# Earlier first input projection with the RMS row folded into it, regrouped matmul passes, and reordered MLP and tail steps

A Trainium2 kernel in Tile, reviewed for correctness before it was run.

## The reference

~~~python
import math
import jax, jax.numpy as jnp
from jax import lax
import numpy as np
D_MODEL = 1024
BATCH = 1
SEQ = 256
DEPTH = 1
D_MIX = D_MODEL
N_MIXERS = 4
GROUP_W = D_MIX // N_MIXERS
CONF_KERNEL = 31
CONF_GROUPS = 4
GN_EPS = 1e-5
SCONV_KERNEL = 3
ATT_HEADS = 4
HEAD_DIM = GROUP_W // ATT_HEADS
MOBA_BLOCK = 256
MOBA_TOP_K = 3
Q_BLOCK = 128
LRU_BLOCKS = 4
LRU_BLOCK_W = GROUP_W // LRU_BLOCKS
LRU_CONV = 4
LRU_C = 8.0
D_FF = 4 * D_MODEL
RMS_EPS = 1e-6
CONF_COLS = 2 * GROUP_W
SC_COLS = 3 * GROUP_W
ATT_COLS = 3 * GROUP_W
LRU_COLS = 2 * GROUP_W
IN_COLS = CONF_COLS + SC_COLS + ATT_COLS + LRU_COLS
kernel_name = "hybrid_parallel_groups_moba_rglru_conv"
def rms_norm(x, g):
    xf = x.astype(jnp.float32)
    y = xf * lax.rsqrt(jnp.mean(xf * xf, axis=-1, keepdims=True) + RMS_EPS)
    return (y * g.astype(jnp.float32)).astype(x.dtype)
def causal_depthwise_conv(x, w):
    k_w, c = w.shape
    return lax.conv_general_dilated(
        x, w[:, None, :].astype(x.dtype), window_strides=(1,), padding=[(k_w - 1, 0)],
        dimension_numbers=("NWC", "WIO", "NWC"), feature_group_count=c)
def group_norm_channels(x, g, b):
    bsz, s, c = x.shape
    xf = x.astype(jnp.float32).reshape(bsz, s, CONF_GROUPS, c // CONF_GROUPS)
    mu = jnp.mean(xf, axis=-1, keepdims=True)
    var = jnp.mean(jnp.square(xf - mu), axis=-1, keepdims=True)
    y = ((xf - mu) * lax.rsqrt(var + GN_EPS)).reshape(bsz, s, c)
    return (y * g.astype(jnp.float32) + b.astype(jnp.float32)).astype(x.dtype)
def conformer_conv_mixer(u, dw_w, dw_b, gn_g, gn_b):
    val, gate = jnp.split(u, 2, axis=-1)
    z = val * jax.nn.sigmoid(gate)
    z = causal_depthwise_conv(z, dw_w) + dw_b
    z = group_norm_channels(z, gn_g, gn_b)
    return jax.nn.silu(z)
def short_conv_mixer(u, conv_w):
    b_gate, c_gate, xs = jnp.split(u, 3, axis=-1)
    return b_gate * causal_depthwise_conv(c_gate * xs, conv_w)
def block_diag(x, w, b):
    bsz, s, c = x.shape
    xg = x.reshape(bsz, s, LRU_BLOCKS, LRU_BLOCK_W)
    return jnp.einsum("bsgi,gij->bsgj", xg, w).reshape(bsz, s, c) + b
def rglru_mixer(u, conv_w, conv_b, wa, ba, wx, bx, lam):
    xr, gate = jnp.split(u, 2, axis=-1)
    xc = causal_depthwise_conv(xr, conv_w) + conv_b
    r = jax.nn.sigmoid(block_diag(xc, wa, ba).astype(jnp.float32))
    i = jax.nn.sigmoid(block_diag(xc, wx, bx).astype(jnp.float32))
    log_a = -LRU_C * r * jax.nn.softplus(-lam.astype(jnp.float32))
    a = jnp.exp(log_a)
    mult = jnp.sqrt(-jnp.expm1(2.0 * log_a))
    bterm = mult * (i * xc.astype(jnp.float32))
    def combine(e1, e2):
        a1, b1 = e1
        a2, b2 = e2
        return a1 * a2, a2 * b1 + b2
    _, h = lax.associative_scan(combine, (a, bterm), axis=1)
    return (h * jax.nn.gelu(gate.astype(jnp.float32))).astype(u.dtype)
def moba_attention(u):
    bsz, s, _ = u.shape
    q, k, v = jnp.split(u.astype(jnp.float32), 3, axis=-1)
    q = q.reshape(bsz, s, ATT_HEADS, HEAD_DIM).transpose(0, 2, 1, 3) * (HEAD_DIM ** -0.5)
    k = k.reshape(bsz, s, ATT_HEADS, HEAD_DIM)
    v = v.reshape(bsz, s, ATT_HEADS, HEAD_DIM)
    nb = -(-s // MOBA_BLOCK)
    pad = nb * MOBA_BLOCK - s
    kp = jnp.pad(k, ((0, 0), (0, pad), (0, 0), (0, 0)))
    vp = jnp.pad(v, ((0, 0), (0, pad), (0, 0), (0, 0)))
    kb = kp.reshape(bsz, nb, MOBA_BLOCK, ATT_HEADS, HEAD_DIM).transpose(0, 3, 1, 2, 4)
    vb = vp.reshape(bsz, nb, MOBA_BLOCK, ATT_HEADS, HEAD_DIM).transpose(0, 3, 1, 2, 4)
    slopes = 2.0 ** (-8.0 * jnp.arange(1, ATT_HEADS + 1, dtype=jnp.float32) / ATT_HEADS)
    kmean = jnp.mean(kb, axis=3)
    gate = jnp.einsum("bhsd,bhnd->bhsn", q, kmean)
    q_blk = jnp.arange(s) // MOBA_BLOCK
    past = jnp.arange(nb)[None, :] < q_blk[:, None]
    gate = jnp.where(past, gate, -jnp.inf)
    topk = max(min(MOBA_TOP_K, nb - 1), 1)
    _, idx = lax.top_k(gate, topk)
    nq = s // Q_BLOCK
    q_c = q.reshape(bsz, ATT_HEADS, nq, Q_BLOCK, HEAD_DIM).transpose(0, 2, 1, 3, 4)
    q_c = q_c.reshape(bsz * nq, ATT_HEADS, Q_BLOCK, HEAD_DIM)
    i_c = idx.reshape(bsz, ATT_HEADS, nq, Q_BLOCK, topk).transpose(0, 2, 1, 3, 4)
    i_c = i_c.reshape(bsz * nq, ATT_HEADS, Q_BLOCK, topk)
    b_ids = jnp.repeat(jnp.arange(bsz), nq)
    n_ids = jnp.tile(jnp.arange(nq), bsz)
    hh = jnp.arange(ATT_HEADS)[:, None, None]
    offs = jnp.arange(MOBA_BLOCK)
    def one_block(args):
        qc, ic, b, n = args
        kbb = kb[b]
        vbb = vb[b]
        t = n * Q_BLOCK + jnp.arange(Q_BLOCK)
        own = (n * Q_BLOCK) // MOBA_BLOCK
        k_own = kbb[:, own]
        v_own = vbb[:, own]
        s_pos = own * MOBA_BLOCK + offs
        d_own = (t[:, None] - s_pos[None, :]).astype(jnp.float32)
        s_own = jnp.einsum("hqd,hkd->hqk", qc, k_own) - slopes[:, None, None] * d_own
        s_own = jnp.where(d_own >= 0, s_own, -jnp.inf)
        kg = kbb[hh, ic]
        vg = vbb[hh, ic]
        sel_pos = ic[..., None] * MOBA_BLOCK + offs
        d_sel = (t[None, :, None, None] - sel_pos).astype(jnp.float32)
        s_sel = jnp.einsum("hqd,hqjkd->hqjk", qc, kg) - slopes[:, None, None, None] * d_sel
        s_sel = jnp.where((ic < own)[..., None], s_sel, -jnp.inf)
        scores = jnp.concatenate([s_sel.reshape(ATT_HEADS, Q_BLOCK, topk * MOBA_BLOCK), s_own], axis=-1)
        p = jax.nn.softmax(scores, axis=-1)
        p_sel = p[..., : topk * MOBA_BLOCK].reshape(ATT_HEADS, Q_BLOCK, topk, MOBA_BLOCK)
        p_own = p[..., topk * MOBA_BLOCK:]
        return (jnp.einsum("hqjk,hqjkd->hqd", p_sel, vg)
                + jnp.einsum("hqk,hkd->hqd", p_own, v_own))
    out = lax.map(one_block, (q_c, i_c, b_ids, n_ids))
    out = out.reshape(bsz, nq, ATT_HEADS, Q_BLOCK, HEAD_DIM).transpose(0, 1, 3, 2, 4)
    return out.reshape(bsz, s, GROUP_W).astype(u.dtype)
def setup_inputs(seed: int = 0) -> dict:
    key = jax.random.key(seed)
    ks = jax.random.split(key, 24)
    f32 = jnp.float32
    def nrm(k, shape, scale):
        return jax.random.normal(k, shape, f32) * scale
    def gain(k, shape):
        return 1.0 + 0.05 * jax.random.normal(k, shape, f32)
    u = jax.random.uniform(ks[20], (DEPTH, GROUP_W), f32, 0.9, 0.999)
    base = u ** (1.0 / LRU_C)
    lru_lam = jnp.log(base) - jnp.log1p(-base)
    return {
        "x": jax.random.normal(ks[0], (BATCH, SEQ, D_MODEL), f32),
        "pre_mix_g": gain(ks[1], (DEPTH, D_MODEL)),
        "w_in": nrm(ks[2], (DEPTH, D_MODEL, IN_COLS), D_MODEL ** -0.5),
        "conf_dw_w": nrm(ks[3], (DEPTH, CONF_KERNEL, GROUP_W), CONF_KERNEL ** -0.5),
        "conf_dw_b": nrm(ks[4], (DEPTH, GROUP_W), 0.02),
        "conf_gn_g": gain(ks[5], (DEPTH, GROUP_W)),
        "conf_gn_b": nrm(ks[6], (DEPTH, GROUP_W), 0.02),
        "sconv_w": nrm(ks[7], (DEPTH, SCONV_KERNEL, GROUP_W), SCONV_KERNEL ** -0.5),
        "lru_conv_w": nrm(ks[8], (DEPTH, LRU_CONV, GROUP_W), LRU_CONV ** -0.5),
        "lru_conv_b": nrm(ks[9], (DEPTH, GROUP_W), 0.02),
        "lru_wa": nrm(ks[10], (DEPTH, LRU_BLOCKS, LRU_BLOCK_W, LRU_BLOCK_W), LRU_BLOCK_W ** -0.5),
        "lru_ba": nrm(ks[11], (DEPTH, GROUP_W), 0.02),
        "lru_wx": nrm(ks[12], (DEPTH, LRU_BLOCKS, LRU_BLOCK_W, LRU_BLOCK_W), LRU_BLOCK_W ** -0.5),
        "lru_bx": nrm(ks[13], (DEPTH, GROUP_W), 0.02),
        "lru_lam": lru_lam,
        "w_out": nrm(ks[14], (DEPTH, D_MIX, D_MODEL), D_MIX ** -0.5),
        "post_mix_g": gain(ks[15], (DEPTH, D_MODEL)),
        "pre_mlp_g": gain(ks[16], (DEPTH, D_MODEL)),
        "mlp_w1": nrm(ks[17], (DEPTH, D_MODEL, D_FF), D_MODEL ** -0.5),
        "mlp_w2": nrm(ks[18], (DEPTH, D_FF, D_MODEL), D_FF ** -0.5),
        "post_mlp_g": gain(ks[19], (DEPTH, D_MODEL)),
    }
def reference(x, pre_mix_g, w_in, conf_dw_w, conf_dw_b, conf_gn_g, conf_gn_b, sconv_w,
              lru_conv_w, lru_conv_b, lru_wa, lru_ba, lru_wx, lru_bx, lru_lam, w_out,
              post_mix_g, pre_mlp_g, mlp_w1, mlp_w2, post_mlp_g):
    splits = [CONF_COLS, CONF_COLS + SC_COLS, CONF_COLS + SC_COLS + ATT_COLS]
    for l in range(DEPTH):
        h = rms_norm(x, pre_mix_g[l])
        u = h @ w_in[l]
        u_conf, u_sc, u_att, u_lru = jnp.split(u, splits, axis=-1)
        y_a = conformer_conv_mixer(u_conf, conf_dw_w[l], conf_dw_b[l], conf_gn_g[l], conf_gn_b[l])
        y_b = short_conv_mixer(u_sc, sconv_w[l])
        y_c = moba_attention(u_att)
        y_d = rglru_mixer(u_lru, lru_conv_w[l], lru_conv_b[l], lru_wa[l], lru_ba[l],
                          lru_wx[l], lru_bx[l], lru_lam[l])
        y = jnp.concatenate([y_a, y_b, y_c, y_d], axis=-1) @ w_out[l]
        x = x + rms_norm(y, post_mix_g[l])
        h = rms_norm(x, pre_mlp_g[l])
        m = jnp.square(jax.nn.relu(h @ mlp_w1[l])) @ mlp_w2[l]
        x = x + rms_norm(m, post_mlp_g[l])
    return x
_drawn_inputs = setup_inputs
def setup_inputs(seed=0):
    import zlib
    import numpy as np
    out = dict(_drawn_inputs(seed))
    spreads = {}
    factors = {'conf_dw_b': 3.614, 'conf_gn_b': 7.267, 'lru_ba': 59.076, 'lru_bx': 35.296}
    for name, (base, spread) in spreads.items():
        noise = np.random.default_rng([zlib.crc32(name.encode()), seed]).standard_normal(out[name].shape)
        drawn = base * np.exp(spread * noise) if base else spread * noise
        out[name] = __import__('jax').numpy.asarray(drawn.astype(out[name].dtype))
    for name, factor in factors.items():
        out[name] = (out[name] * factor).astype(out[name].dtype)
    return out
~~~

## The kernel before

This version passed the check below.

Parts that the change does not touch are left out, as marked.

~~~python
from collections import deque
from contextlib import ExitStack
import concourse.bass as bass
import concourse.tile as tile
from concourse import mybir
from concourse.masks import make_identity
from concourse._compat import with_exitstack
F32 = mybir.dt.float32
F32R = mybir.dt.float32r
BF16 = mybir.dt.bfloat16
AF = mybir.ActivationFunctionType
ALU = mybir.AluOpType
AX = mybir.AxisListType
PSUM = bass.MemoryType.PSUM
P = 128
S = 256
D = 1024
KT = D // P
NW = 2048
WARM = 12
RMS_EPS = 1e-6
GN_EPS = 1e-5
CK, SK, LK = 31, 3, 4
HEADS = 4
HD = 64
SLOPES = [2.0 ** (-8.0 * (h + 1) / HEADS) for h in range(HEADS)]
C_CW, C_CB, C_GG, C_GB, C_SW = 0, 31, 32, 33, 34
C_LW, C_LB, C_BA, C_BX, C_LAM = 37, 41, 42, 43, 44
NPAR = 45
C_PRE = 2 * NPAR
C_MLP = C_PRE + KT
PCOLS = C_MLP + KT
HEAD = (("x0", "w0"), ("x1", "w1"), ("x2", "x3", "w2"), ("x4", "x5", "w3"), ("x6", "x7", "w4"), ("w5", "w6"), ("w7",))
HOFF = {b: PCOLS + i * S for i, b in enumerate(sum(HEAD, ()))}
HCOLS = PCOLS + 2 * KT * S
# ... lines 36 to 45 left out
def hybrid_layer(ctx, tc, x, head, win, wout, w1, w2, gates, rows, out):
    nc = tc.nc
    V, A, G, T, Q = (InOrder(tc, e) for e in (nc.vector, nc.scalar, nc.gpsimd, nc.tensor, nc.sync))
    cst = ctx.enter_context(tc.tile_pool(name="cst", bufs=1))
    wts = ctx.enter_context(tc.tile_pool(name="wts", bufs=4))
    big = ctx.enter_context(tc.tile_pool(name="big", bufs=1))
    few = ctx.enter_context(tc.tile_pool(name="few", bufs=2))
    wk_ctx = tc.tile_pool(name="wk", bufs=1)
    wk = wk_ctx.__enter__()
    pacc = ctx.enter_context(tc.tile_pool(name="pacc", bufs=1, space=PSUM))
    turn = {"mm": 0, "sm": 0}
    def pbank(tag, name):
        return pacc.tile([P, 512], F32, tag=tag, name=name)
    def in_turn(kind, name):
        turn[kind] += 1
        return pbank(f"{kind}{turn[kind] % 2}", name)
    def sm(name):
        return in_turn("sm", name)
    def mm(name):
# ... lines 65 to 73 left out
    def new_raw(n):
        k = seq[n]
        raw[k] = wts.tile([P, NW], F32, tag="raw", name=f"raw_{k[0]}{k[1]}")
        return raw[k], src[k[0]][k[1]]
    def load(n, parts=1):
        if n < len(seq):
            w, d = new_raw(n)
            for i in range(parts):
                c = slice(i * NW // parts, (i + 1) * NW // parts)
                Q.dma_start(w[:, c], d[:, c])
    def part(i, parts):
        return slice(i * NW // parts, (i + 1) * NW // parts)
    def split_hi(n, i=0, parts=1):
        if n < len(seq):
            k = seq[n]
            if i == 0:
                hi[k] = wts.tile([P, NW], F32R, tag="hi", name=f"hi_{k[0]}{k[1]}")
            c = part(i, parts)
            A.activation(hi[k][:, c], raw[k][:, c], AF.Copy)
    def split_lo(n, i=0, parts=1):
        if n < len(seq):
            k = seq[n]
            if i == 0:
                lo[k] = wts.tile([P, NW], F32R, tag="lo", name=f"lo_{k[0]}{k[1]}", bufs=3)
            c = part(i, parts)
            V.tensor_tensor(lo[k][:, c], raw[k][:, c], hi[k][:, c].bitcast(F32), op=ALU.subtract)
    def split(n, parts=1):
        for i in range(parts):
            split_hi(n, i, parts)
            split_lo(n, i, parts)
    prm = cst.tile([P, PCOLS], F32, name="prm")
    hd = big.tile([P, HCOLS], F32, tag="yy", name="hd")
    xs = [cst.tile([P, D], F32, name=f"x{t}") for t in range(2)]
    gw = wk.tile([P, 4, P], F32, name="gw")
# ... lines 108 to 112 left out
    def hb(b):
        return hd[:, HOFF[b]:HOFF[b] + S]
    def xpair(k):
        a, b = HOFF[f"x{k}"], HOFF[f"x{k + 1}"] - HOFF[f"x{k}"]
        return hd[:, a:a + 2 * b].rearrange("p (k c) -> p k c", c=b)[:, :, :S]
    load(1, 2)
    load(2, 2)
    load(3)
    warm = cst.tile([P, 256], BF16, name="warm")
# ... lines 122 to 125 left out
    def pc(t, c, n=1):
        return prm[:, t * NPAR + c:t * NPAR + c + n]
    eps_r = cst.tile([P, 1], F32, name="eps_r")
    G.memset(eps_r, RMS_EPS)
    eps_g = cst.tile([P, 1], F32, name="eps_g")
    G.memset(eps_g, GN_EPS)
    ones = cst.tile([P, 1], F32, name="ones")
    G.memset(ones, 1.0)
    ident = cst.tile([P, P], F32, name="ident")
    G.memset(ident, 1.0)
    G.affine_select(out=ident, in_=ident, pattern=[[-1, P]], compare_op=ALU.is_equal, fill=0.0, base=0,
                    channel_multiplier=1)
    hF = wts.tile([P, KT, S], F32, tag="hi", name="hF")
    hT = big.tile([P, KT, S], F32R, tag="hT", name="hT")
    hL = big.tile([P, KT, S], F32R, tag="hL", name="hL")
    sq = [wk.tile([P, 2, 2, S], F32, name="sq", tag=t) for t in ("sqx", "pTs")]
    sq = [q[:, i] for q in sq for i in range(2)]
    def bank(b, name):
        return mm(name) if b < 0 else pacc.tile([P, 512], F32, tag=f"acc{b}", name=name)
    pu0 = [bank(b, f"pu0_{j}") for j, b in enumerate((-1, 0))]
    def native(k):
        for j in range(2):
            T.matmul(pu0[j][:, :S], hb(f"w{k}")[:, j * P:(j + 1) * P], hF[:, k, :], start=(k == 0), stop=(k == KT - 1))
    lam = hd[:, C_LAM:C_LAM + NPAR + 1:NPAR]
    spn = cst.tile([P, 2], F32, name="spn")
    spp = cst.tile([P, 2], F32, name="spp")
    nl = wk.tile([P, 2], F32, name="nl")
    ab = wk.tile([P, 2], F32, name="ab")
    e = wk.tile([P, 2], F32, name="e")
    sr = wk.tile([P, 2], F32, name="sr")
    s2 = wk.tile([P, 2], F32, name="s2")
    q = wk.tile([P, 2], F32, name="q_")
    A.preload_act_table(AF.Exp)
    def hf(k):
        V.tensor_scalar(hF[:, k, :], hb(f"x{k}"), hd[:, C_PRE + k:C_PRE + k + 1], None, op0=ALU.mult)
    def square(k):
        A.activation(sq[k // 2], xpair(k), AF.Square)
    def add(a, b):
        V.tensor_tensor(a, a, b, op=ALU.add)
    def h_hi(k):
        A.activation(hT[:, k:k + 2, :], hF[:, k:k + 2, :], AF.Copy)
    def h_lo(k):
        V.tensor_tensor(hL[:, k:k + 2, :], hF[:, k:k + 2, :], hT[:, k:k + 2, :].bitcast(F32), op=ALU.subtract)
    hf(0)
    hf(1)
    V.tensor_scalar(nl, lam, -1.0, None, op0=ALU.mult)
    square(0)
    h_hi(0)
    hf(2)
    V.tensor_tensor(ab, nl, lam, op=ALU.max)
    A.activation(e, ab, AF.Exp, scale=-1.0)
    G.tensor_copy(prm, hd[:, :PCOLS])
    hf(3)
# ... lines 179 to 182 left out
    h_hi(2)
    hf(5)
    add(sq[0], sq[2])
    square(6)
    A.preload_act_table(AF.Sqrt)
    hf(6)
    hf(7)
    add(sq[0], sq[3])
    V.tensor_scalar(sr, e, 2.0, None, op0=ALU.add)
    add(sq[0][:, 0], sq[0][:, 1])
    V.reciprocal(sr, sr)
    h_hi(4)
    h_hi(6)
    h_lo(0)
    h_lo(2)
    for k in range(5):
        native(k)
    R1 = cst.tile([P, S], F32, name="R1")
    R2 = cst.tile([P, S], F32, name="R2")
    rstd = cst.tile([P, 2], F32, name="rstd")
    pss = sm("pss")
    for t in range(2):
        T.matmul(pss[:, t:t + 1], sq[0][:, 0, t * P:(t + 1) * P], ones, start=True, stop=True)
    A.activation(rstd, pss[:, 0:2], AF.Sqrt, bias=eps_r, scale=1.0 / D)
    V.reciprocal(rstd, rstd)
    h_lo(4)
    native(5)
    pr = sm("pR")
    for t in range(2):
        T.transpose(pr[:, t * P:(t + 1) * P], rstd[:, t:t + 1].to_broadcast([P, P]), ident)
    native(6)
    native(7)
    zpad = wk.tile([P, 2, CK - 1 + S], F32, name="zpad")
    G.memset(zpad[:, :, :CK - 1], 0.0)
    xpad = wk.tile([P, 2, LK - 1 + S], F32, name="xpad")
    G.memset(xpad[:, :, :LK - 1], 0.0)
    cpad = wk.tile([P, 2, SK - 1 + S], F32, name="cpad")
    G.memset(cpad[:, :, :SK - 1], 0.0)
    identb = cst.tile([P, P], BF16, name="identb")
    G.tensor_copy(identb, ident)
    bones = cst.tile([P, P], F32, name="bones")
    G.memset(bones, 0.0)
    G.memset(bones[0:64, 0:64], 1.0 / 64)
    G.memset(bones[64:128, 64:128], 1.0 / 64)
    bone2 = cst.tile([P, 2], F32, name="bone2")
    G.memset(bone2, 0.0)
    G.memset(bone2[0:64, 0:1], 1.0 / 64)
    G.memset(bone2[64:128, 1:2], 1.0 / 64)
    dist = wk.tile([P, S], F32, name="dist")
# ... lines 232 to 234 left out
    alibi = wk.tile([P, HEADS, S], BF16, name="alibi")
    vaug = wk.tile([P, 2, HEADS, HD + 1], F32, name="vaug")
# ... lines 237 to 240 left out
    for n in (15, 13, 11, 9, 7, 5, 3, 1):
        G.tensor_tensor(q, q, s2, op=ALU.mult)
        G.tensor_scalar(q, q, 1.0 / n, None, op0=ALU.add)
    G.tensor_tensor(q, q, sr, op=ALU.mult)
    G.tensor_scalar(q, q, 2.0, None, op0=ALU.mult)
    G.tensor_scalar(nl, nl, 0.0, None, op0=ALU.max)
    G.tensor_tensor(q, q, nl, op=ALU.add)
    G.tensor_scalar(spn, q, -8.0, None, op0=ALU.mult)
    G.tensor_scalar(spp, q, 4.0, None, op0=ALU.mult)
    yy = big.tile([P, 2, KT, S], F32R, tag="yy", name="yy")
    yT, yL = yy[:, 0], yy[:, 1]
    st = {}
    def f3(name, bufs=1, tag=None):
        return wk.tile([P, 2, S], F32, name=name, tag=tag or name, bufs=bufs)
    def y_hi_(k, yf):
        A.activation(yT[:, k:k + 2, :], yf, AF.Copy)
    def y_lo_(k, yf):
        V.tensor_tensor(yL[:, k:k + 2, :], yf, yT[:, k:k + 2, :].bitcast(F32), op=ALU.subtract)
    def two(pu):
        return pu.rearrange("p (j t) -> p j t", j=2)
    def proj(n, between=None):
        c = seq[n][1]
        pu = mm(f"pu{c}")
        H, L = hi["in", c], lo["in", c]
        for j in range(2):
            if j and between:
                between()
            o = pu[:, j * S:(j + 1) * S]
            for k in range(KT):
                ws = slice(j * 1024 + k * P, j * 1024 + (k + 1) * P)
                T.matmul(o, H[:, ws], hT[:, k, :], start=(k == 0), stop=False)
                T.matmul(o, H[:, ws], hL[:, k, :], start=False, stop=False)
                T.matmul(o, L[:, ws], hT[:, k, :], start=False, stop=(k == KT - 1))
        return two(pu)
    def proj_v(n):
        c = seq[n][1]
        pu = mm(f"pu{c}")
        H = hi["in", c].rearrange("p (j k n) -> p k j n", j=2, k=KT)
        L = lo["in", c].rearrange("p (j k n) -> p k j n", j=2, k=KT)
        for t in range(2):
            o = pu[:, t * S:(t + 1) * S]
            for k in range(KT):
                a, b = hT[:, k, t * P:(t + 1) * P], hL[:, k, t * P:(t + 1) * P]
                T.matmul(o, a, H[:, k], start=(k == 0), stop=False)
                T.matmul(o, a, L[:, k], start=False, stop=False)
                T.matmul(o, b, H[:, k], start=False, stop=(k == KT - 1))
        return two(pu)
    cacc = f3("cacc")
    taps = [deque((j, t) for j in range(1, CK)) for t in range(2)]
    def tap(j, t):
        V.scalar_tensor_tensor(cacc[:, t, :], zpad[:, t, j:j + S], pc(t, C_CW + j), cacc[:, t, :],
                               op0=ALU.mult, op1=ALU.add)
    def run_taps(n, t=None):
        c = t if t is not None else int(len(taps[1]) > len(taps[0]))
        for _ in range(n):
            c = c if taps[c] else 1 - c
            if taps[c]:
                tap(*taps[c].popleft())
            c = c if t is not None else 1 - c
    def conf_gate(t):
        g = st["cg", t] = wk.tile([P, S], F32, name="cg", tag="la")
        V.tensor_tensor(g, pu[t][0], R1, op=ALU.mult)
        s = st["sig", t] = wk.tile([P, S], F32, name="sig", tag="lt")
        A.activation(s, g, AF.Sigmoid)
    def conf_val(t):
        g = st["cg", t]
        V.tensor_tensor(g, pu[t][1], R1, op=ALU.mult)
        V.tensor_tensor(zpad[:, t, CK - 1:], g, st["sig", t], op=ALU.mult)
        A.activation(cacc[:, t, :], zpad[:, t, 0:S], AF.Identity, scale=pc(t, C_CW), bias=pc(t, C_CB))
    def gn_mean():
        pm = sm("pm")
        for t in range(2):
            T.matmul(pm[:, t * S:(t + 1) * S], bones, cacc[:, t, :], start=True, stop=True)
# ... lines 314 to 317 left out
    def gn_var():
        pv = sm("pvar")
        for t in range(2):
            for i in range(2):
                c = (2 * t + i) * 2
                T.matmul(pv[:, c:c + 2], st["zsq"][:, t, i * P:(i + 1) * P], bone2, start=True, stop=True)
        rs = st["rs"] = wk.tile([P, 8], F32, name="rs")
        A.activation(rs, pv[:, 0:8], AF.Sqrt, bias=eps_g)
        V.reciprocal(rs, rs)
        rx = st["rx"] = f3("rx", tag="ig").rearrange("p j t -> p (j t)")
        A.activation(rx.rearrange("p (c n) -> p c n", n=64), rs.unsqueeze(2).to_broadcast([P, 8, 64]), AF.Copy)
        A.preload_act_table(AF.Silu)
    def gn_out():
        pr = sm("prs")
        for c in range(4):
            T.transpose(pr[:, c * P:(c + 1) * P], st["rx"][:, c * P:(c + 1) * P], ident)
        zc = st["zc"]
        y = st["cy"] = f3("yf", bufs=2)
        for t in range(2):
            V.tensor_tensor(zc[:, t, :], zc[:, t, :], pr[:, t * S:(t + 1) * S], op=ALU.mult)
            for o in (yT, y):
                A.activation(o[:, t, :], zc[:, t, :], AF.Silu, scale=pc(t, C_GG), bias=pc(t, C_GB))
        A.preload_act_table(AF.Sqrt)
    def gn_lo():
        y = st["cy"]
        for t in range(2):
            split_lo(13, t, 2)
            V.tensor_tensor(yL[:, t, :], y[:, t, :], yT[:, t, :].bitcast(F32), op=ALU.subtract)
    def scaled(o, pu, r=None):
        V.tensor_tensor(o, pu, (R1 if r is None else r)[:, None, :].to_broadcast([P, 2, S]), op=ALU.mult)
    def lru_conv(pu):
# ... lines 349 to 373 left out
    def lru_scan():
# ... lines 375 to 384 left out
        V.tensor_tensor(st["ly"], h, st["ge"], op=ALU.mult)
    def evac(name, pu, tag=None, r=None):
        st[name] = f3(name, tag=tag)
        scaled(st[name], pu, r)
# ... lines 389 to 392 left out
    def att_scores():
        q, k = st["q"], st["k"]
        st["p"] = wk.tile([P, HEADS, 3 * P], F32, name="prob", tag="sqx")
        st["ps"] = []
        for i in range(2):
            n = (i + 1) * P
            ps = [sm("psc") if i == 0 else pacc.tile([P, 512], F32, tag=f"acc{o}", name="psc1") for o in range(2)]
            ps = [x_[:, :2 * n].rearrange("p (h s) -> p h s", s=n) for x_ in ps]
            for j in range(2):
# ... lines 402 to 405 left out
                for o in range(2):
                    T.matmul(ps[o][:, j, :], identb, alibi[:, 2 * j + o, S - n:S], start=False, stop=True)
            st["ps"].append(ps)
    def att_softmax():
        p = st["p"]
        mx = wk.tile([P, 8], F32, name="mx")
        mn = wk.tile([P, 8], F32, name="mn")
        for i in range(2):
# ... lines 414 to 416 left out
            run_taps(1)
            V.tensor_scalar(mn[:, 4 * i:4 * i + 4], mx[:, 4 * i:4 * i + 4], -0.125, None, op0=ALU.mult)
            for o in range(2):
                for j in range(2):
                    c = 4 * i + 2 * o + j
                    A.activation(p[:, 2 * j + o, (P if i else 0):(3 * P if i else P)], ps[o][:, j, :], AF.Exp,
                                 scale=0.125, bias=mn[:, c:c + 1])
    def att_ptrans():
        p = st["p"]
        pT = st["pT"] = wk.tile([P, 3, HEADS, P], F32, name="pTs", tag="pTs")
        for b in range(3):
            pt = sm("ptp") if b < 2 else bank(2, "ptp2")
            for h in range(HEADS):
                T.transpose(pt[:, h * P:(h + 1) * P], p[:, h, b * P:(b + 1) * P], ident)
            A.activation(pT[:, b], pt.rearrange("p (h q) -> p h q", h=HEADS), AF.Copy)
    def att_pv():
        pT, v = st["pT"], vaug
        ao = st["ao"] = wk.tile([P, 2, HEADS, HD], F32, name="ao")
        rc = wk.tile([P, 2, HEADS, 1], F32, name="rc")
        for i in range(2):
            po = sm("po")[:, 0:HEADS * (HD + 1)].rearrange("p (h d) -> p h d", h=HEADS)
            for h in range(HEADS):
                for b in range(i + 1):
                    T.matmul(po[:, h, :], pT[:, i + b, h, :], v[:, b, h, :], start=(b == 0), stop=(b == i))
            V.reciprocal(rc[:, i], po[:, :, HD:HD + 1])
            for h in range(HEADS):
                A.activation(ao[:, i, h, :], po[:, h, 0:HD], AF.Copy, scale=rc[:, i, h, :])
    def att_out():
        pt = sm("pao")
        for t in range(2):
            for i in range(2):
                T.transpose(pt[:, t * S + i * P:t * S + (i + 1) * P], st["ao"][:, i, 2 * t:2 * t + 2, :], ident)
        y_hi_(4, two(pt))
        run_taps(4)
        y_lo_(4, two(pt))
    def sc_conv(pu):
        V.tensor_tensor(cpad[:, :, SK - 1:], pu, st["sc_c"], op=ALU.mult)
        acc = st["sacc"] = f3("sacc", tag="k")
        for t in range(2):
            A.activation(acc[:, t, :], cpad[:, t, 0:S], AF.Copy, scale=pc(t, C_SW))
        run_taps(3)
        split_lo(11)
        for j in range(1, SK):
            for t in range(2):
                V.scalar_tensor_tensor(acc[:, t, :], cpad[:, t, j:j + S], pc(t, C_SW + j), acc[:, t, :],
                                       op0=ALU.mult, op1=ALU.add)
    gr = []
    def grow(i):
        g = cst.tile([P, D], F32, name=f"grow{i}")
        Q.dma_start(g, rows[i:i + 1, :].to_broadcast([P, D]))
        gr.append(g)
    pu = {}
    load(4)
    split_hi(1, 0, 2)
    A.activation(R1, pr[:, :S], AF.Copy)
    split_lo(1, 0, 2)
    h_lo(6)
    split_hi(1, 1, 2)
    A.preload_act_table(AF.Sigmoid)
    A.activation(R2, R1, AF.Square)
    pu[0] = [p_[:, :S] for p_ in pu0]
    conf_gate(0)
    split_lo(1, 1, 2)
    pu[1] = proj(1)
    pu[1] = [pu[1][:, t] for t in range(2)]
    split_hi(2, 0, 2)
    conf_val(0)
    split_hi(2, 1, 2)
    split_lo(2, 0, 2)
    run_taps(2, 0)
    split_lo(2, 1, 2)
    split_hi(3)
    pu[2] = proj(2)
    conf_gate(1)
    run_taps(1, 0)
    split_lo(3)
    split_hi(4)
    conf_val(1)
    load(5)
    Q.dma_start(gw, gates)
    run_taps(2, 0)
    run_taps(1)
    for h in range(HEADS):
        G.tensor_scalar(alibi[:, h, :], dist, 8.0 * SLOPES[h], None, op0=ALU.mult)
    pu[3] = proj(3)
    load(6)
    lru_conv(pu[2])
    split_lo(4)
    split_hi(5)
    lru_taps()
    pu[4] = proj(4)
    evac("q", pu[3])
    load(7)
    split_lo(5)
    split_hi(6)
    run_taps(10)
    lru_gates()
# ... lines 514 to 520 left out
    run_taps(6)
    split_hi(7)
    att_scores()
    lru_exp()
    split_lo(7)
    run_taps(3)
    pu[6] = proj(6)
    load(11)
    att_v(pu[5])
    split_hi(8)
    split_hi(9)
    att_softmax()
    split_lo(8)
    pu[7] = proj(7)
    A.activation(st["lt"], st["lt"], AF.Sqrt)
    evac("ge", pu[6])
    A.activation(st["ge"], st["ge"], AF.Gelu_apprx_tanh)
    A.preload_act_table(AF.Sqrt)
    att_ptrans()
    run_taps(2)
    lru_scan()
    Q.dma_start(xs[0], x[0:P, :])
    Q.dma_start(xs[1], x[P:, :])
    pu[8] = proj(8)
    split_lo(9)
    evac("sc_c", pu[7], tag="q", r=R2)
# ... lines 547 to 562 left out
    acc = [[pacc.tile([P, 512], F32, tag=f"acc{2 * t + h}", name=f"acc{t}{h}") for h in range(2)] for t in range(2)]
    def half(h):
        return slice(h * 512, (h + 1) * 512)
    def wide(name, c, a_hi, a_lo, t, o, cs, first, last):
        H, L = hi[name, c], lo[name, c]
# ... lines 568 to 603 left out
    h2 = big.tile([P, KT, S], F32R, tag="hT", name="h2T")
    h2L = big.tile([P, KT, S], F32R, tag="hL", name="h2L")
    x1 = xs
    q2 = [cst.tile([P, 1], F32, name=f"q2_{t}") for t in range(2)]
    us = [wk.tile([P, D], F32, name=f"u{t}", tag=("sqx", "pTs")[t]) for t in range(2)]
    sss = [few.tile([P, 2], F32, name="ss2") for t in range(2)]
    def row_u(t, h, g, u):
        V.tensor_tensor(u[:, half(h)], acc[t][h], g[:, half(h)], op=ALU.mult)
    def row_sq(t, h, ss):
        scr = few.tile([P, D], BF16, name="scr", bufs=1)
# ... lines 614 to 616 left out
    def row_rstd(ss):
        r = few.tile([P, 1], F32, name="r")
# ... lines 619 to 639 left out
    def h2_lo(t, h):
        for b in range(4):
# ... lines 642 to 644 left out
            V.scalar_tensor_tensor(h2L[o], i, g, h2[o].bitcast(F32), op0=ALU.mult, op1=ALU.subtract)
    def x1_out(t, h, r, parts=1):
        for i in range(parts):
            c = slice(h * 512 + i * 512 // parts, h * 512 + (i + 1) * 512 // parts)
            V.scalar_tensor_tensor(x1[t][:, c], us[t][:, c], r, x1[t][:, c], op0=ALU.mult, op1=ALU.add)
    pz = []
    def up0(t, k, which):
        H, L = hi["w1", 0], lo["w1", 0]
        ws = slice(k * S, (k + 1) * S)
        for i in which:
            T.matmul(pz[0][:, t * S:(t + 1) * S], (h2, h2, h2L)[i][:, k, t * P:(t + 1) * P], (H, L, H)[i][:, ws],
                     start=(k == 0 and i == 0), stop=(k == KT - 1 and i == 2))
    for n in (12, 13):
        for h in range(2):
# ... lines 659 to 670 left out
    mix(12, 1, 1)
    split_hi(15, 0, 2)
    split_hi(15, 1, 2)
    split_lo(15, 0, 2)
    h2_trans(0, 0)
# ... lines 676 to 684 left out
    mix(13, 1, 1)
    pz.append(bank(0, "pz"))
    for k in range(6):
        up0(0, k, (0, 1, 2))
# ... lines 689 to 700 left out
    h2_trans(1, 1)
    h2_hi(1, 1)
    h2_lo(1, 1)
    split_lo(15, 1, 2)
    for k in range(KT // 2):
        up0(1, k, (2,))
    for k in range(KT // 2, KT):
        up0(1, k, (0, 1))
    for k in range(KT // 2, KT):
        up0(1, k, (2,))
    load(17)
    grow(1)
    wk_ctx.__exit__(None, None, None)
    wk = ctx.enter_context(tc.tile_pool(name="wk2", bufs=2))
    FORMS = 13
    SEVEN = (2, 3, 4, 5, 6, 8, 9, 10, 11, 12)
    BLOCK = {(0, 0): 0, (1, 1): 1, (1, 0): 2, (0, 1): 3}
    B = 512
    mf, mh, ml, th, tl = {}, {}, {}, {}, {}
    def up(c, between=None):
        pu = pbank("mm0", f"pm{c}")
        H, L = hi["w1", c], lo["w1", c]
        for j in range(2):
            if j and between:
                between()
            o = pu[:, j * S:(j + 1) * S]
            for i, (w, h) in enumerate(((H, h2), (H, h2L), (L, h2))):
                for k in range(KT):
                    ws = slice(k * S + j * P, k * S + (j + 1) * P)
                    T.matmul(o, w[:, ws], h[:, k, :], start=(i == 0 and k == 0), stop=(i == 2 and k == KT - 1))
        return pu
    def relu2(c, pu):
        r = wk.tile([P, 512], F32, name="mr", bufs=1)
        A.activation(r, pu, AF.Relu)
        m = mf[c] = wk.tile([P, 8 * P], F32, name="mf", bufs=2)
        A.activation(m[:, :512], r, AF.Square)
    def mblocks(c, i, n=1):
        return mf[c][:, i * P:(i + n) * P]
    def act_sums(c):
        if c not in SEVEN and c < FORMS:
            pairs = mf[c][:, :4 * P].rearrange("p (i t n) -> p i t n", t=2, n=P)
            V.tensor_tensor(mblocks(c, 4, 2).rearrange("p (i n) -> p i n", n=P), pairs[:, :, 1], pairs[:, :, 0],
                            op=ALU.subtract)
        elif c < FORMS:
            V.tensor_tensor(mblocks(c, 4), mblocks(c, 0), mblocks(c, 1), op=ALU.subtract)
            V.tensor_tensor(mblocks(c, 5, 2).rearrange("p (i n) -> p i n", n=P),
                            mf[c].rearrange("p (i n) -> p i n", n=P)[:, 0:5:4, :],
                            mblocks(c, 2)[:, None, :].to_broadcast([P, 2, P]), op=ALU.add)
            V.tensor_tensor(mblocks(c, 7), mblocks(c, 3), mblocks(c, 6), op=ALU.subtract)
    def act_cols(c):
        return slice(P, 8 * P) if c in SEVEN else slice(0, (6 if c < FORMS else 4) * P)
    def act_hi(c):
        cs = act_cols(c)
        mh[c] = wk.tile([P, 8 * P], F32R, name="mh", bufs=2)
        A.activation(mh[c][:, cs], mf[c][:, cs], AF.Copy)
    def act_lo(c):
        cs = act_cols(c)
        ml[c] = wk.tile([P, 8 * P], F32R, name="ml", bufs=2)
        V.tensor_tensor(ml[c][:, cs], mf[c][:, cs], mh[c][:, cs].bitcast(F32), op=ALU.subtract)
    trs = big.tile([P, 2, NW], F32, tag="yy", name="trs")
    tr = {}
    def t_sums(c):
        if c in SEVEN:
            r = raw["w2", c]
            t = tr[c] = trs[:, c % 2]
            V.tensor_tensor(t[:, :2 * B].rearrange("p (i n) -> p i n", n=B),
                            r[:, None, 3 * B:].to_broadcast([P, 2, B]),
                            r[:, :2 * B].rearrange("p (i n) -> p i n", n=B), op=ALU.subtract)
            V.tensor_tensor(t[:, 2 * B:3 * B], r[:, :B], t[:, B:2 * B], op=ALU.subtract)
            V.tensor_tensor(t[:, 3 * B:], r[:, 2 * B:3 * B], t[:, 2 * B:3 * B], op=ALU.subtract)
    def t_hi(c):
        if c in SEVEN:
            th[c] = wk.tile([P, NW], F32R, name="th", bufs=2)
            A.activation(th[c], tr[c], AF.Copy)
    def t_lo(c):
        if c in SEVEN:
            tl[c] = wk.tile([P, NW], F32R, name="tl", bufs=2)
            V.tensor_tensor(tl[c], tr[c], th[c].bitcast(F32), op=ALU.subtract)
    def w2_hi(c):
        k = "w2", c
        hi[k] = wts.tile([P, NW], F32R, tag="hi", name=f"hi_w2{c}")
        cs = slice(0, 3 * B if c in SEVEN else NW)
        A.activation(hi[k][:, cs], raw[k][:, cs], AF.Copy)
    def w2_lo(c):
        k = "w2", c
        lo[k] = wts.tile([P, NW], F32R, tag="lo", name=f"lo_w2{c}", bufs=3)
        cs = slice(0, 3 * B if c in SEVEN else NW)
        V.tensor_tensor(lo[k][:, cs], raw[k][:, cs], hi[k][:, cs].bitcast(F32), op=ALU.subtract)
    hi["w2", 0] = wts.tile([P, NW], F32R, tag="hi", name="hi_w20")
    lo["w2", 0] = wts.tile([P, NW], F32R, tag="lo", name="lo_w20", bufs=3)
# ... lines 791 to 796 left out
    def act0():
# ... lines 798 to 802 left out
        mh[0] = wk.tile([P, 8 * P], F32R, name="mh", bufs=2)
        ml[0] = wk.tile([P, 8 * P], F32R, name="ml", bufs=2)
# ... lines 805 to 812 left out
    PRODUCTS = (("acc0", 1, 0), ("acc1", 3, 2), ("acc2", 7, 1), ("sm0", 5, 4), ("mm1", 4, 5), ("sm1", 6, 6), ("acc3", 2, 7))
    EIGHT = (("acc1", 1, 0), ("acc1", 3, 2), ("acc3", 0, 0), ("acc3", 2, 2), ("sm0", 0, 3), ("sm0", 2, 1), ("acc2", 4, 3),
             ("acc2", 5, 1))
    M = {}
    def part_of(i, parts):
        return slice(i * B // parts, (i + 1) * B // parts)
    def down7(c):
        for tag, a, b in PRODUCTS if c in SEVEN else EIGHT:
# ... lines 821 to 824 left out
            H, L = (hi["w2", c], lo["w2", c]) if b < 4 else (th[c], tl[c])
            parts = 2 if b in (6, 7) else 1
            for i in range(parts):
                o, w = M[tag][:, part_of(i, parts)], slice(b % 4 * B + i * B // parts, b % 4 * B + (i + 1) * B // parts)
                T.matmul(o, ah, H[:, w], start=first and i == 0, stop=False)
                T.matmul(o, ah, L[:, w], start=False, stop=False)
                T.matmul(o, al, H[:, w], start=False, stop=(c == FORMS - 1 and i == parts - 1))
    cs_ = [trs[:, 0, t * D:(t + 1) * D] for t in range(2)]
    pieces = {}
    last = {}
    def quarters():
        un = wk.tile([P, 512], F32, name="un", bufs=1)
        A.activation(cs_[1][:, :512], M["acc0"], AF.Copy)
        V.tensor_tensor(un, M["sm1"], cs_[1][:, :512], op=ALU.add)
        V.tensor_tensor(cs_[0][:, :512], M["mm1"], un, op=ALU.add)
# ... lines 840 to 842 left out
        last["id"] = wk.tile([P, P], F32R, name="identr", bufs=1)
        A.activation(last["id"], ident, AF.Copy)
        last["h"] = wk.tile([P, 512], F32R, name="lh", bufs=1)
        A.activation(last["h"], cs_[1][:, 512:], AF.Copy)
        last["l"] = wk.tile([P, 512], F32R, name="ll", bufs=1)
        V.tensor_tensor(last["l"], cs_[1][:, 512:], last["h"].bitcast(F32), op=ALU.subtract)
        pieces.update({(0, 0): (slice(0, 512), M["acc3"]), (0, 1): (slice(512, 1024), pbank("acc0", "c22")),
                       (1, 0): (slice(0, 512), M["acc1"]), (1, 1): (slice(512, 768), M["acc2"][:, :256]),
                       (1, 2): (slice(768, 1024), pbank("sm0", "c12")[:, :256])})
    def down(c, t, n, cs, o, first, last):
        H, L = hi["w2", c], lo["w2", c]
        for k in range(2):
            ms = slice(k * S + t * P, k * S + (t + 1) * P)
            b = BLOCK[k, n] * B
            w = slice(b + cs.start, b + cs.stop)
            T.matmul(o, mh[c][:, ms], H[:, w], start=first and k == 0, stop=False, skip_group_check=True)
            T.matmul(o, mh[c][:, ms], L[:, w], start=False, stop=False, skip_group_check=True)
            T.matmul(o, ml[c][:, ms], H[:, w], start=False, stop=last and k == 1, skip_group_check=True)
    def last_down(n, t, h):
        cols, o = pieces[t, h]
        half_ = min(h, 1)
        if t and h and n == FORMS:
            for p_ in ("h", "l"):
                T.matmul(o, last["id"], last[p_][:, (h - 1) * 256:h * 256], start=(h == 2 and p_ == "h"), stop=False,
                         skip_group_check=True)
        down(n, t, half_, slice(cols.start - half_ * 512, cols.stop - half_ * 512), o, (t, h) == (0, 1) and n == FORMS,
             n == 15)
    def w1_at(c):
        return 13 + 2 * c
    load(18)
    w2_first(1)
    def token_factor(t):
        scr = few.tile([P, D], BF16, name="scr", bufs=1)
        ss = few.tile([P, 1], F32, name="ss")
        A.activation(scr, x1[t], AF.Square, accum_out=ss)
        V.tensor_scalar(q2[t], ss, 1.0 / D, RMS_EPS, op0=ALU.mult, op1=ALU.add)
        V.reciprocal(q2[t], q2[t])
    pm_ = up(1, act0)
    load(19)
    for c in range(1, 16):
        if c == FORMS + 1:
            quarters()
        if c < 15:
            split_hi(w1_at(c + 1))
        if c > 1:
            t_sums(c)
        w2_hi(c)
        if c < 15:
            split_lo(w1_at(c + 1))
        if c == 1:
            t_sums(c)
        w2_lo(c)
        load(w1_at(c) + 5)
        t_hi(c)
        relu2(c, pm_)
        act_sums(c)
        t_lo(c)
        act_hi(c)
        act_lo(c)
        if c <= FORMS:
            down7(c - 1)
        elif c == FORMS + 1:
            for t, h in sorted(pieces):
                last_down(FORMS, t, h)
        load(w1_at(c) + 6)
        if c == 7:
            token_factor(0)
            token_factor(1)
        if c < 15:
            pm_ = up(c + 1)
    u = wk.tile([P, 2, D], F32, name="u", tag="th")
    u = [u[:, t] for t in range(2)]
    sss = [few.tile([P, 3], F32, name="ss2") for t in range(2)]
    def last_sq(t, h):
        cols, o = pieces[t, h]
        if not (t and h):
            V.tensor_tensor(cs_[t][:, cols], o, cs_[t][:, cols], op=ALU.add)
            o = cs_[t][:, cols]
        A.activation(scrl[:, :cols.stop - cols.start], o, AF.Square, scale=q2[t],
                     accum_out=sss[t][:, h:h + 1])
    def last_u(t, h):
        cols, o = pieces[t, h]
        o = o if t and h else cs_[t][:, cols]
        V.scalar_tensor_tensor(u[t][:, cols], o, q2[t], gr[1][:, cols], op0=ALU.mult, op1=ALU.mult)
    def finish(t, parts):
        n = 1 + t
        r = few.tile([P, 1], F32, name="r")
        A.activation(r, sss[t][:, n:n + 1], AF.Sqrt, bias=sss[t][:, n - 1:n], scale=1.0 / D)
        V.reciprocal(r, r)
        for a, b in parts:
            c = slice(a, b)
            V.scalar_tensor_tensor(u[t][:, c], u[t][:, c], r, x1[t][:, c], op0=ALU.mult, op1=ALU.add)
            Q.dma_start(out[t * P:(t + 1) * P, c], u[t][:, c])
    def last_sum(t, h):
        if h == 0:
            V.tensor_scalar(sss[t][:, 0:1], sss[t][:, 0:1], 1.0 / D, RMS_EPS, op0=ALU.mult, op1=ALU.add)
        else:
            V.scalar_tensor_tensor(sss[t][:, 1:2], sss[t][:, 1:2], 1.0 / D, sss[t][:, 0:1], op0=ALU.mult, op1=ALU.add)
    scrl = few.tile([P, D], BF16, name="scr", bufs=1)
    for n in (14, 15):
        for h in range(2):
            last_down(n, 0, h)
    for h in range(2):
        last_sq(0, h)
        if h == 0:
            last_sum(0, 0)
        last_u(0, h)
    finish(0, ((0, 512), (512, 1024)))
    for h in range(3):
        for n in (14, 15):
            last_down(n, 1, h)
        last_sq(1, h)
        if h < 2:
            last_sum(1, h)
        last_u(1, h)
    finish(1, ((0, 384), (384, 768), (768, 1024)))
def kernel(**inputs):
    import numpy as np
    import concourse.bacc as bacc
    from concourse.bass_utils import run_bass_kernel_spmd
    a = {k: np.asarray(v) for k, v in inputs.items()}
    con = np.ascontiguousarray
    arrays = {}
    arrays["x"] = con(a["x"][0])
    w = a["w_in"][0].reshape(KT, P, 20, P)
    wi = w.reshape(KT, P, 10, 2, P).transpose(2, 1, 3, 0, 4).reshape(10, P, NW).copy()
    wi[1] = w[:, :, (3, 1)].transpose(1, 2, 0, 3).reshape(P, NW)
    arrays["win"] = wi
    arrays["wout"] = con(a["w_out"][0].reshape(4, 2, P, D).transpose(0, 2, 1, 3).reshape(4, P, NW))
    arrays["w1"] = con(a["mlp_w1"][0].reshape(KT, P, 16, 256).transpose(2, 1, 0, 3).reshape(16, P, NW))
    w2 = a["mlp_w2"][0].reshape(16, 2, P, 2, 512)
# ... lines 974 to 981 left out
    gates = np.zeros((P, 4, P), a["lru_wa"].dtype)
    for w, nm in enumerate(("lru_wa", "lru_wx")):
        for b in range(4):
            r = (b % 2) * 64
# ... lines 986 to 989 left out
    arrays = {n: arrays[n] for n in names}
    nc = bacc.Bacc("TRN2", target_bir_lowering=False, num_devices=1)
    args = [nc.dram_tensor(f"in_{n}_dram", v.shape, mybir.dt.from_np(v.dtype), kind="ExternalInput").ap()
            for n, v in arrays.items()]
    out = nc.dram_tensor("out_0_dram", (S, D), F32, kind="ExternalOutput").ap()
    with tile.TileContext(nc) as tc:
        hybrid_layer(tc, *args, out)
    r = run_bass_kernel_spmd(nc, [{f"in_{n}_dram": v for n, v in arrays.items()}], core_ids=[0])
    return r.results[0]["out_0_dram"].reshape(1, S, D)
~~~

## The change

The change keeps the tensor engine busy while the first norm's reciprocal root is computed. The native fp32 products run in a row, and the first split projection starts before the root is ready, with its transposes placed after the projection's first pass. Projections through `proj` now run as three whole passes (high by high, high by low, low by high). In the MLP, chunk 7 joins the seven-product form and the per-chunk scalar and vector work is reordered. In the tail, the first token tile's finish is interleaved with the second tile's products.

~~~diff
--- before.py
+++ after.py
@@ -141,9 +141,9 @@
     sq = [wk.tile([P, 2, 2, S], F32, name="sq", tag=t) for t in ("sqx", "pTs")]
     sq = [q[:, i] for q in sq for i in range(2)]
     def bank(b, name):
         return mm(name) if b < 0 else pacc.tile([P, 512], F32, tag=f"acc{b}", name=name)
-    pu0 = [bank(b, f"pu0_{j}") for j, b in enumerate((-1, 0))]
+    pu0 = [bank(b, f"pu0_{j}") for j, b in enumerate((0, 1))]
     def native(k):
         for j in range(2):
             T.matmul(pu0[j][:, :S], hb(f"w{k}")[:, j * P:(j + 1) * P], hF[:, k, :], start=(k == 0), stop=(k == KT - 1))
     lam = hd[:, C_LAM:C_LAM + NPAR + 1:NPAR]
@@ -194,25 +194,22 @@
     h_hi(4)
     h_hi(6)
     h_lo(0)
     h_lo(2)
-    for k in range(5):
+    for k in range(7):
         native(k)
     R1 = cst.tile([P, S], F32, name="R1")
     R2 = cst.tile([P, S], F32, name="R2")
     rstd = cst.tile([P, 2], F32, name="rstd")
     pss = sm("pss")
     for t in range(2):
         T.matmul(pss[:, t:t + 1], sq[0][:, 0, t * P:(t + 1) * P], ones, start=True, stop=True)
-    A.activation(rstd, pss[:, 0:2], AF.Sqrt, bias=eps_r, scale=1.0 / D)
-    V.reciprocal(rstd, rstd)
-    h_lo(4)
-    native(5)
-    pr = sm("pR")
-    for t in range(2):
-        T.transpose(pr[:, t * P:(t + 1) * P], rstd[:, t:t + 1].to_broadcast([P, P]), ident)
-    native(6)
     native(7)
+    def row_of_rstd():
+        pr = sm("pR")
+        for t in range(2):
+            T.transpose(pr[:, t * P:(t + 1) * P], rstd[:, t:t + 1].to_broadcast([P, P]), ident)
+        A.activation(R1, pr[:, :S], AF.Copy)
     zpad = wk.tile([P, 2, CK - 1 + S], F32, name="zpad")
     G.memset(zpad[:, :, :CK - 1], 0.0)
     xpad = wk.tile([P, 2, LK - 1 + S], F32, name="xpad")
     G.memset(xpad[:, :, :LK - 1], 0.0)
@@ -257,21 +254,20 @@
     def y_lo_(k, yf):
         V.tensor_tensor(yL[:, k:k + 2, :], yf, yT[:, k:k + 2, :].bitcast(F32), op=ALU.subtract)
     def two(pu):
         return pu.rearrange("p (j t) -> p j t", j=2)
+    def passes(o, H, L, x_hi, x_lo, ws, between=None):
+        for i, (w, h) in enumerate(((H, x_hi), (H, x_lo), (L, x_hi))):
+            for k in range(KT):
+                T.matmul(o, w[:, ws(k)], h[:, k, :], start=(i == 0 and k == 0), stop=(i == 2 and k == KT - 1))
+            if between and i == 0:
+                between()
     def proj(n, between=None):
         c = seq[n][1]
         pu = mm(f"pu{c}")
-        H, L = hi["in", c], lo["in", c]
         for j in range(2):
-            if j and between:
-                between()
-            o = pu[:, j * S:(j + 1) * S]
-            for k in range(KT):
-                ws = slice(j * 1024 + k * P, j * 1024 + (k + 1) * P)
-                T.matmul(o, H[:, ws], hT[:, k, :], start=(k == 0), stop=False)
-                T.matmul(o, H[:, ws], hL[:, k, :], start=False, stop=False)
-                T.matmul(o, L[:, ws], hT[:, k, :], start=False, stop=(k == KT - 1))
+            passes(pu[:, j * S:(j + 1) * S], hi["in", c], lo["in", c], hT, hL,
+                   lambda k: slice(j * 1024 + k * P, j * 1024 + (k + 1) * P), None if j else between)
         return two(pu)
     def proj_v(n):
         c = seq[n][1]
         pu = mm(f"pu{c}")
@@ -466,20 +462,23 @@
         Q.dma_start(g, rows[i:i + 1, :].to_broadcast([P, D]))
         gr.append(g)
     pu = {}
     load(4)
-    split_hi(1, 0, 2)
-    A.activation(R1, pr[:, :S], AF.Copy)
+    split_hi(1, 0, 4)
+    A.activation(rstd, pss[:, 0:2], AF.Sqrt, bias=eps_r, scale=1.0 / D)
+    V.reciprocal(rstd, rstd)
+    h_lo(4)
+    h_lo(6)
+    split_hi(1, 1, 4)
     split_lo(1, 0, 2)
-    h_lo(6)
+    pu[1] = proj(1, row_of_rstd)
+    pu[1] = [pu[1][:, t] for t in range(2)]
     split_hi(1, 1, 2)
     A.preload_act_table(AF.Sigmoid)
     A.activation(R2, R1, AF.Square)
     pu[0] = [p_[:, :S] for p_ in pu0]
     conf_gate(0)
     split_lo(1, 1, 2)
-    pu[1] = proj(1)
-    pu[1] = [pu[1][:, t] for t in range(2)]
     split_hi(2, 0, 2)
     conf_val(0)
     split_hi(2, 1, 2)
     split_lo(2, 0, 2)
@@ -712,9 +711,9 @@
     grow(1)
     wk_ctx.__exit__(None, None, None)
     wk = ctx.enter_context(tc.tile_pool(name="wk2", bufs=2))
     FORMS = 13
-    SEVEN = (2, 3, 4, 5, 6, 8, 9, 10, 11, 12)
+    SEVEN = range(2, FORMS)
     BLOCK = {(0, 0): 0, (1, 1): 1, (1, 0): 2, (0, 1): 3}
     B = 512
     mf, mh, ml, th, tl = {}, {}, {}, {}, {}
     def up(c, between=None):
@@ -883,23 +882,20 @@
         if c == FORMS + 1:
             quarters()
         if c < 15:
             split_hi(w1_at(c + 1))
-        if c > 1:
-            t_sums(c)
+        t_sums(c)
         w2_hi(c)
         if c < 15:
             split_lo(w1_at(c + 1))
-        if c == 1:
-            t_sums(c)
+        relu2(c, pm_)
+        t_hi(c)
+        act_sums(c)
+        act_hi(c)
         w2_lo(c)
         load(w1_at(c) + 5)
-        t_hi(c)
-        relu2(c, pm_)
-        act_sums(c)
+        act_lo(c)
         t_lo(c)
-        act_hi(c)
-        act_lo(c)
         if c <= FORMS:
             down7(c - 1)
         elif c == FORMS + 1:
             for t, h in sorted(pieces):
@@ -923,12 +919,14 @@
     def last_u(t, h):
         cols, o = pieces[t, h]
         o = o if t and h else cs_[t][:, cols]
         V.scalar_tensor_tensor(u[t][:, cols], o, q2[t], gr[1][:, cols], op0=ALU.mult, op1=ALU.mult)
-    def finish(t, parts):
+    def last_root(t):
         n = 1 + t
         r = few.tile([P, 1], F32, name="r")
         A.activation(r, sss[t][:, n:n + 1], AF.Sqrt, bias=sss[t][:, n - 1:n], scale=1.0 / D)
+        return r
+    def finish(t, r, parts):
         V.reciprocal(r, r)
         for a, b in parts:
             c = slice(a, b)
             V.scalar_tensor_tensor(u[t][:, c], u[t][:, c], r, x1[t][:, c], op0=ALU.mult, op1=ALU.add)
@@ -946,17 +944,19 @@
         last_sq(0, h)
         if h == 0:
             last_sum(0, 0)
         last_u(0, h)
-    finish(0, ((0, 512), (512, 1024)))
+    r = last_root(0)
     for h in range(3):
         for n in (14, 15):
             last_down(n, 1, h)
         last_sq(1, h)
         if h < 2:
             last_sum(1, h)
         last_u(1, h)
-    finish(1, ((0, 384), (384, 768), (768, 1024)))
+        if h == 0:
+            finish(0, r, ((0, 512), (512, 1024)))
+    finish(1, last_root(1), ((0, 384), (384, 768), (768, 1024)))
 def kernel(**inputs):
     import numpy as np
     import concourse.bacc as bacc
     from concourse.bass_utils import run_bass_kernel_spmd
~~~

## The check

The check is the build for the chip, then a run in the instruction-level simulator with its race detector on. The run must end, and the outputs must be finite and agree with the reference within bounds. The ways it can end:

A. it passes
B. a data race: two accesses to the same memory (SBUF, PSUM or DRAM) that nothing orders, a PSUM bank conflict among them
C. a semaphore race: a wait that different increments can meet, or an increment or clear that is not ordered with a wait and can change what the wait sees
D. deadlock or hang: instructions wait on each other for ever, whether the build finds the cycle, the simulator stops, or the run times out
E. NaN or inf turns up in an output or on the way
F. wrong values: finite, but they differ from the reference by more than the check allows
G. a read of memory that was never written or still holds another tile's data, or an access out of bounds
H. the build refuses the kernel: no space, an operand or instruction that the hardware rules do not allow, or a check of the builder such as low-precision accumulation
I. the chip stops the program with an error

## The review, before the run

**Least trusted place: the new position of `pu[1] = proj(1, row_of_rstd)`.** The emitted order is now:

- `split_hi(1, 0, 4)` writes `hi` columns 0:512.
- `split_hi(1, 1, 4)` writes `hi` columns 512:1024.
- `split_lo(1, 0, 2)` writes `lo` columns 0:1024.
- `pu[1] = proj(1, row_of_rstd)` runs.
- `split_hi(1, 1, 2)` writes `hi` columns 1024:2048.
- `split_lo(1, 1, 2)`, after `conf_gate(0)`, writes `lo` columns 1024:2048.

One call of `proj` runs `for j in range(2)`, with weight slices `slice(j * 1024 + k * P, j * 1024 + (k + 1) * P)`. For `j = 0` these lie in 0:1024 and are written. For `j = 1` they lie in 1024:2048 of both `H` and `L`, and no instruction emitted so far has written them.

Dependencies follow the order in which the code emits accesses. The `j = 1` matmuls therefore get no wait on the later splits. Instead, the later splits wait for the matmuls as write-after-read. The accesses are ordered, so this is not a race, but the order is the wrong one. In the old code `proj(1)` stood after `split_lo(1, 1, 2)`.

What those bytes hold: the `hi` tag has four slots. `hF` takes the first and is still live around here, and `hi_in1` is the second tile of the tag. `lo_in1` is the first tile of `lo`. Both halves are therefore fresh SBUF that the simulator filled with NaN, not an earlier tile's data. The 24 matmuls of `j = 1` read it as stationary operand. The result is `pu[1][1]`, which `conf_val(1)` puts into `zpad`, so the output cannot survive even if the read itself is let through.

**Checked and found safe**

- `pu0` in `acc0` and `acc1`: two banks, one group each. Both are read by `conf_gate(0)` and `conf_val(0)`, long before `att_scores` takes these tags.
- `mm` parity: it shifts by one, but successive projections still alternate. `pu[1]` is read by `conf_gate(1)` and `conf_val(1)` before `proj(3)` reuses its bank.
- `row_of_rstd`: `rstd` is emitted before `proj(1)`, and `R1` is written inside it, before `R2` and `conf_gate(0)`. The transposes go to an `sm` bank while an `mm` group is open. By the PSUM page of the Trainium skill, a start flag clears bits only in its own bank, so the open sum survives.
- `passes`: one start and one stop per half. The second half's start comes after the first half is complete, and it clears bits, not data. The lambda is called within its own trip, so `j` is right.
- `hT` and `hL`: `h_lo(4)` and `h_lo(6)` are now both emitted before `proj(1)`.
- `SEVEN = range(2, FORMS)`: chunk 7 gets its sums, `th`, `tl` and products under the same test. `t_sums(1)` is a no-op. Trip 7 uses `trs[:, 1]`, last read by `t_lo(5)`. The products read `w2` blocks 0, 1 and 2 only, which `w2_hi` and `w2_lo` cover.
- Loads: `load(w1_at(c) + 5)` still follows the readers of the raw slot it needs, `t_sums`, `w2_hi` and `w2_lo` of trip c-1 (`w2_first` for c = 1). `load(w1_at(c) + 6)` follows both splits of the next `w1` chunk.
- `th` and `tl` slots: two each. Trip c needs trip c-2's tile, last read by `down7(c-2)` in trip c-1.
- Tail: `last_root(0)` follows both sums of tile 0. The `r` tag has two slots, and `finish(0, r, ...)` uses the first before `last_root(1)`.
- Deadlock: scalar and vector wait on matmuls emitted earlier, and no engine waits on a later instruction.

The remaining doubt is only which form the report takes: a read of unwritten memory, or the NaN that follows from it.

A 2%, B 2%, C 1%, D 2%, E 32%, F 3%, G 55%, H 2%, I 1%.

Forecast: G

## The result

The version read memory that it had not written, or went out of bounds.

~~~text
RuntimeError: Attempt to read data for sbuf tensor hi_in1_237 (id: 47) accessed memory that's uninitialized
~~~

## The repair

A later version passed the same check. Against the failing version:

~~~diff
--- before.py
+++ after.py
@@ -255,24 +255,26 @@
         V.tensor_tensor(yL[:, k:k + 2, :], yf, yT[:, k:k + 2, :].bitcast(F32), op=ALU.subtract)
     def two(pu):
         return pu.rearrange("p (j t) -> p j t", j=2)
     def passes(o, H, L, x_hi, x_lo, ws, between=None):
         for i, (w, h) in enumerate(((H, x_hi), (H, x_lo), (L, x_hi))):
             for k in range(KT):
                 T.matmul(o, w[:, ws(k)], h[:, k, :], start=(i == 0 and k == 0), stop=(i == 2 and k == KT - 1))
             if between and i == 0:
                 between()
-    def proj(n, between=None):
+    def proj_half(n, pu, j, between=None):
         c = seq[n][1]
-        pu = mm(f"pu{c}")
+        passes(pu[:, j * S:(j + 1) * S], hi["in", c], lo["in", c], hT, hL,
+               lambda k: slice(j * 1024 + k * P, j * 1024 + (k + 1) * P), between)
+    def proj(n):
+        pu = mm(f"pu{seq[n][1]}")
         for j in range(2):
-            passes(pu[:, j * S:(j + 1) * S], hi["in", c], lo["in", c], hT, hL,
-                   lambda k: slice(j * 1024 + k * P, j * 1024 + (k + 1) * P), None if j else between)
+            proj_half(n, pu, j)
         return two(pu)
     def proj_v(n):
         c = seq[n][1]
         pu = mm(f"pu{c}")
         H = hi["in", c].rearrange("p (j k n) -> p k j n", j=2, k=KT)
         L = lo["in", c].rearrange("p (j k n) -> p k j n", j=2, k=KT)
         for t in range(2):
             o = pu[:, t * S:(t + 1) * S]
             for k in range(KT):
@@ -464,26 +466,28 @@
     pu = {}
     load(4)
     split_hi(1, 0, 4)
     A.activation(rstd, pss[:, 0:2], AF.Sqrt, bias=eps_r, scale=1.0 / D)
     V.reciprocal(rstd, rstd)
     h_lo(4)
     h_lo(6)
     split_hi(1, 1, 4)
     split_lo(1, 0, 2)
-    pu[1] = proj(1, row_of_rstd)
-    pu[1] = [pu[1][:, t] for t in range(2)]
+    pu1 = mm("pu1")
+    proj_half(1, pu1, 0, row_of_rstd)
+    pu[1] = [two(pu1)[:, t] for t in range(2)]
     split_hi(1, 1, 2)
     A.preload_act_table(AF.Sigmoid)
     A.activation(R2, R1, AF.Square)
     pu[0] = [p_[:, :S] for p_ in pu0]
     conf_gate(0)
     split_lo(1, 1, 2)
+    proj_half(1, pu1, 1)
     split_hi(2, 0, 2)
     conf_val(0)
     split_hi(2, 1, 2)
     split_lo(2, 0, 2)
     run_taps(2, 0)
     split_lo(2, 1, 2)
     split_hi(3)
     pu[2] = proj(2)
     conf_gate(1)
~~~

## Which parts matter

Each of these was run through the same check:

- the repair without its part at lines 481 to 481 (from `split_hi(2, 0, 2)`) of the failing version: read memory that it had not written, or went out of bounds ("RuntimeError: Attempt to read data for psum tensor pu1_246 (id: 5) accessed memory that's uninitialized")

## Why

**The fault.** The change moved `pu[1] = proj(1, row_of_rstd)` ahead of two of the writes that feed it. Before that call the new order writes only these parts of the chunk's split weights:

- `split_hi(1, 0, 4)` writes `hi` columns 0:512.
- `split_hi(1, 1, 4)` writes `hi` columns 512:1024.
- `split_lo(1, 0, 2)` writes `lo` columns 0:1024.

The writes of columns 1024:2048 come after the call: `split_hi(1, 1, 2)` directly, and `split_lo(1, 1, 2)` after `conf_gate(0)`.

`proj` does both halves in one call, by `for j in range(2)` with `slice(j * 1024 + k * P, j * 1024 + (k + 1) * P)`. For `j = 0` the slices cover 0:1024, which are written. For `j = 1` they cover 1024:2048, which nothing has written yet.

Dependencies follow the order in which the code emits accesses. The `j = 1` matmuls therefore get no wait on the later splits, and the later splits are held behind those matmuls as write-after-read. Timing cannot rescue the read.

In the second half the first pass uses `H`, beginning with columns 1024:1152. That is why the message names `hi_in1_237`. The upper half of `lo` was unwritten too, but it is read only in the third pass, which the run did not reach.

In the version before the change, `pu[1] = proj(1)` stood after `split_lo(1, 1, 2)`, so every column was written first.

**What removes it.** The repair cuts the call in two.

- `proj_half(1, pu1, 0, row_of_rstd)` stays early and reads only columns 0:1024.
- `proj_half(1, pu1, 1)` is placed after `split_lo(1, 1, 2)`, so its reads follow both upper-half writes.

This is a cure: the second half now reads the intended weights, and the complete repair passed.

The run without the late call supports both steps. It no longer complains of `hi_in1`, because the early call has stopped reading the upper half. It fails instead on `pu1_246`, because `pu1` columns 256:512 are then never produced. Those columns are `pu[1][1]`, which `conf_val(1)` reads through `pu[t][1]`. Deferring the second half without issuing it only moves the unwritten read from SBUF to PSUM.

**What has nothing to do with it.** The simpler `proj(n)`, which calls `proj_half` twice, keeps the same matmuls for the other projections. `passes` is untouched. The new bank assignment of `pu0`, `SEVEN = range(2, FORMS)`, the MLP reordering and the split `finish` remain in the passing version, so none of them fails this check.

**Another repair.** Moving `split_hi(1, 1, 2)` and `split_lo(1, 1, 2)` above the whole `proj` call would also put the writes first (not run). Moving the whole call below `split_lo(1, 1, 2)` would not do. `row_of_rstd` writes `R1` inside it, and `R2` and `conf_gate(0)` would then read `R1` unwritten (not run).

**Not settled.** The message names the tensor, not the columns. That they lie in 1024:2048 follows from the slices. No run separates the helper refactoring from the rest.

## On a chip

It would do harm on a chip: the `j = 1` matmuls would multiply by whatever bytes lay in the upper halves of the `hi` and `lo` tiles, since the split writes are ordered after the reads. The result flows through `pu[1][1]` into `zpad` and so into the output. This rests on the order of the code; nothing was run on a chip.

## The review in hindsight

The review was right in cause and letter. The deciding step was to write down the column range of each split before `proj(1, row_of_rstd)` and set it against the slices of both trips of `for j in range(2)`. From there it saw that the later splits become write-after-read followers, which ruled out a race and left an ordered read of bytes never written.

It also traced the bad half to `pu[1][1]` and `conf_val(1)`. The run without the late call fits this: its message names `pu1`, though not the columns or the reader.

The one soft spot is the doubt kept at the end between "a read of unwritten memory, or the NaN that follows from it", with 32% on E. The bytes were fresh, and the tool objected at the matmul's read, before any NaN could spread. The places it called safe stand in the version that passed, except that the lambda and the call that takes `row_of_rstd` moved from `proj` to `proj_half`.

## What to carry to other kernels

When a call moves earlier to fill idle time, list the column ranges written before its new position and compare them with every range it reads, over all trips of its inner loops. A producer written in pieces and a consumer that takes all of it in one call are easily reordered so that only the first pieces are ready. Tracked dependencies do not mend this, because a write emitted after a read simply waits for the read. If only part of the call can move, split the call, and make sure that the remaining part is still issued, after its inputs are written and before its result is read.
